# Gated FFN: seven-product (Winograd) form for three gate/up column blocks, with the transposes and the down projection regrouped by output half

A Trainium2 kernel in Tile, reviewed for correctness before it was run.

## The reference

~~~python
import math
import jax, jax.numpy as jnp
from jax import lax
import numpy as np
D_MODEL = 2048
BATCH = 1
SEQ = 256
DEPTH = 1
HY_WIDTH = D_MODEL // 2
HY_ORDER = 2
HY_SHORT_CONV = 3
HY_EMB_DIM = 33
HY_FILTER_HIDDEN = 64
HY_FAST_DECAY_PCT = 0.3
HY_SLOW_DECAY_PCT = 1.5
HY_DECAY_TARGET = 1e-2
HY_MIN_DECAY = math.log(HY_DECAY_TARGET) / HY_SLOW_DECAY_PCT
HY_MAX_DECAY = math.log(HY_DECAY_TARGET) / HY_FAST_DECAY_PCT
CF_WIDTH = D_MODEL // 2
CF_KERNEL = 31
FFN_HIDDEN = -(-8 * D_MODEL // (3 * 256)) * 256
N_IN = 3 * HY_WIDTH + 2 * CF_WIDTH + 2 * D_MODEL
EPS = 1e-6
kernel_name = "hyena_conformer_gated_hybrid_block"
def rms_norm(x, g):
    xf = x.astype(jnp.float32)
    y = xf * lax.rsqrt(jnp.mean(xf * xf, axis=-1, keepdims=True) + EPS)
    return (y * g.astype(jnp.float32)).astype(x.dtype)
def layer_norm(x, g, b):
    xf = x.astype(jnp.float32)
    mu = jnp.mean(xf, axis=-1, keepdims=True)
    var = jnp.mean(jnp.square(xf - mu), axis=-1, keepdims=True)
    y = (xf - mu) * lax.rsqrt(var + EPS)
    return (y * g.astype(jnp.float32) + b.astype(jnp.float32)).astype(x.dtype)
def depthwise_conv(u, w, b):
    pad = w.shape[0] // 2
    y = lax.conv_general_dilated(
        u, w[:, None, :].astype(u.dtype), window_strides=(1,), padding=[(pad, pad)],
        dimension_numbers=("NWC", "WIO", "NWC"), feature_group_count=u.shape[-1])
    return y + b.astype(u.dtype)
def hyena_filters_freq(L, w1, b1, fr1, w2, b2, fr2, w3):
    f32 = jnp.float32
    t = jnp.linspace(0.0, 1.0, L, dtype=f32)[:, None]
    bands = (HY_EMB_DIM - 1) // 2
    w = 2.0 * math.pi * jnp.arange(L, dtype=f32)[:, None] / L
    f = jnp.linspace(1e-4, bands - 1, bands, dtype=f32)[None, :]
    z = jnp.concatenate([t, jnp.cos(f * w), -jnp.sin(f * w)], axis=-1)
    h = jnp.sin(fr1.astype(f32) * (z @ w1.astype(f32) + b1.astype(f32)))
    h = jnp.sin(fr2.astype(f32) * (h @ w2.astype(f32) + b2.astype(f32)))
    k = (h @ w3.astype(f32)).reshape(L, HY_ORDER, 2, HY_WIDTH)
    deltas = jnp.linspace(HY_MIN_DECAY, HY_MAX_DECAY, HY_WIDTH, dtype=f32)
    k = k * jnp.exp(-t * jnp.abs(deltas))[:, None, None, :]
    k_fwd = k[:, :, 0]
    k_bwd = k[1:, :, 1]
    l1 = jnp.sum(jnp.abs(k_fwd), axis=0) + jnp.sum(jnp.abs(k_bwd), axis=0)
    two_sided = jnp.concatenate(
        [k_fwd, jnp.zeros((1, HY_ORDER, HY_WIDTH), f32), k_bwd[::-1]], axis=0) / l1
    return jnp.fft.rfft(two_sided, axis=0)
def fft_long_conv(u, kf, bias):
    L = u.shape[1]
    uf32 = u.astype(jnp.float32)
    uf = jnp.fft.rfft(uf32, n=2 * L, axis=1)
    y = jnp.fft.irfft(uf * kf[None], n=2 * L, axis=1)[:, :L]
    return (y + uf32 * bias.astype(jnp.float32)).astype(u.dtype)
def setup_inputs(seed: int = 0) -> dict:
    key = jax.random.key(seed)
    ks = jax.random.split(key, 26)
    f32 = jnp.float32
    def nrm(k, shape, scale):
        return jax.random.normal(k, (DEPTH,) + shape, f32) * scale
    def gain(k, shape):
        return 1.0 + nrm(k, shape, 0.01)
    return {
        "x": jax.random.normal(ks[0], (BATCH, SEQ, D_MODEL), f32),
        "mix_pre_g": gain(ks[1], (D_MODEL,)),
        "w_in": nrm(ks[2], (D_MODEL, N_IN), D_MODEL ** -0.5),
        "hy_conv_w": nrm(ks[3], (HY_SHORT_CONV, 3 * HY_WIDTH), HY_SHORT_CONV ** -0.5),
        "hy_conv_b": nrm(ks[4], (3 * HY_WIDTH,), 0.01),
        "hy_filt_w1": nrm(ks[5], (HY_EMB_DIM, HY_FILTER_HIDDEN), HY_EMB_DIM ** -0.5),
        "hy_filt_b1": nrm(ks[6], (HY_FILTER_HIDDEN,), 0.01),
        "hy_filt_fr1": gain(ks[7], (HY_FILTER_HIDDEN,)),
        "hy_filt_w2": nrm(ks[8], (HY_FILTER_HIDDEN, HY_FILTER_HIDDEN), HY_FILTER_HIDDEN ** -0.5),
        "hy_filt_b2": nrm(ks[9], (HY_FILTER_HIDDEN,), 0.01),
        "hy_filt_fr2": gain(ks[10], (HY_FILTER_HIDDEN,)),
        "hy_filt_w3": nrm(ks[11], (HY_FILTER_HIDDEN, HY_ORDER * 2 * HY_WIDTH), HY_FILTER_HIDDEN ** -0.5),
        "hy_bias": nrm(ks[12], (HY_ORDER, HY_WIDTH), 1.0),
        "hy_proj": nrm(ks[13], (HY_WIDTH, D_MODEL), HY_WIDTH ** -0.5),
        "cf_dw_w": nrm(ks[14], (CF_KERNEL, CF_WIDTH), CF_KERNEL ** -0.5),
        "cf_dw_b": nrm(ks[15], (CF_WIDTH,), 0.01),
        "cf_ln_g": gain(ks[16], (CF_WIDTH,)),
        "cf_ln_b": nrm(ks[17], (CF_WIDTH,), 0.01),
        "cf_proj": nrm(ks[18], (CF_WIDTH, D_MODEL), CF_WIDTH ** -0.5),
        "w_out": nrm(ks[19], (D_MODEL, D_MODEL), D_MODEL ** -0.5),
        "mix_post_g": gain(ks[20], (D_MODEL,)),
        "ffn_pre_g": gain(ks[21], (D_MODEL,)),
        "ffn_w_gu": nrm(ks[22], (D_MODEL, 2 * FFN_HIDDEN), D_MODEL ** -0.5),
        "ffn_w_down": nrm(ks[23], (FFN_HIDDEN, D_MODEL), FFN_HIDDEN ** -0.5),
        "ffn_post_g": gain(ks[24], (D_MODEL,)),
    }
def reference(x, mix_pre_g, w_in, hy_conv_w, hy_conv_b, hy_filt_w1, hy_filt_b1, hy_filt_fr1,
              hy_filt_w2, hy_filt_b2, hy_filt_fr2, hy_filt_w3, hy_bias, hy_proj,
              cf_dw_w, cf_dw_b, cf_ln_g, cf_ln_b, cf_proj, w_out, mix_post_g,
              ffn_pre_g, ffn_w_gu, ffn_w_down, ffn_post_g):
    L = x.shape[1]
    s1 = 3 * HY_WIDTH
    s2 = s1 + CF_WIDTH
    s3 = s2 + CF_WIDTH
    s4 = s3 + D_MODEL
    for l in range(DEPTH):
        h = rms_norm(x, mix_pre_g[l])
        proj = h @ w_in[l]
        hy_in, cf_a, cf_b = proj[..., :s1], proj[..., s1:s2], proj[..., s2:s3]
        gate_a, gate_b = proj[..., s3:s4], proj[..., s4:]
        hy_in = depthwise_conv(hy_in, hy_conv_w[l], hy_conv_b[l])
        v, x1, x2 = jnp.split(hy_in, 3, axis=-1)
        kf = hyena_filters_freq(L, hy_filt_w1[l], hy_filt_b1[l], hy_filt_fr1[l],
                                hy_filt_w2[l], hy_filt_b2[l], hy_filt_fr2[l], hy_filt_w3[l])
        z = x1 * fft_long_conv(v, kf[:, 0], hy_bias[l, 0])
        y_a = x2 * fft_long_conv(z, kf[:, 1], hy_bias[l, 1])
        u = cf_a * jax.nn.sigmoid(cf_b)
        u = depthwise_conv(u, cf_dw_w[l], cf_dw_b[l])
        y_b = jax.nn.silu(layer_norm(u, cf_ln_g[l], cf_ln_b[l]))
        merged = (jax.nn.sigmoid(gate_a) * (y_a @ hy_proj[l])
                  + jax.nn.sigmoid(gate_b) * (y_b @ cf_proj[l]))
        x = x + rms_norm(merged @ w_out[l], mix_post_g[l])
        h = rms_norm(x, ffn_pre_g[l])
        gu = h @ ffn_w_gu[l]
        gate, up = gu[..., :FFN_HIDDEN], gu[..., FFN_HIDDEN:]
        x = x + rms_norm((jax.nn.silu(gate) * up) @ ffn_w_down[l], ffn_post_g[l])
    return x
_first_inputs = setup_inputs
def setup_inputs(seed=0):
    import zlib
    import numpy as np
    out = dict(_first_inputs(seed))
    spreads = {}
    factors = {'mix_pre_g': 4.05,
     'hy_conv_b': 4.175,
     'hy_filt_b1': 8.0,
     'hy_filt_fr1': 8.0,
     'hy_filt_b2': 8.0,
     'hy_filt_fr2': 31.537,
     'cf_dw_b': 48.856,
     'cf_ln_g': 64.0,
     'cf_ln_b': 64.0,
     'mix_post_g': 32.348,
     'ffn_pre_g': 34.497,
     'ffn_post_g': 60.419}
    for name, (base, spread) in spreads.items():
        noise = np.random.default_rng([zlib.crc32(name.encode()), seed]).standard_normal(out[name].shape)
        drawn = base * np.exp(spread * noise) if base else spread * noise
        out[name] = __import__('jax').numpy.asarray(drawn.astype(out[name].dtype))
    for name, factor in factors.items():
        out[name] = (out[name] * factor).astype(out[name].dtype)
    return out
_narrow_inputs = setup_inputs
def setup_inputs(seed=0):
    out = dict(_narrow_inputs(seed))
    wider = {'cf_ln_g': 7.63,
     'cf_ln_b': 7.63,
     'mix_post_g': 4.85,
     'ffn_pre_g': 4.99,
     'ffn_post_g': 7.23}
    for name, times in wider.items():
        mean = out[name].mean()
        out[name] = (mean + times * (out[name] - mean)).astype(out[name].dtype)
    return out
_drawn_inputs = setup_inputs
def setup_inputs(seed=0):
    import zlib
    import numpy as np
    out = dict(_drawn_inputs(seed))
    spreads = {}
    factors = {'hy_conv_b': 2.673}
    for name, (base, spread) in spreads.items():
        noise = np.random.default_rng([zlib.crc32(name.encode()), seed]).standard_normal(out[name].shape)
        drawn = base * np.exp(spread * noise) if base else spread * noise
        out[name] = __import__('jax').numpy.asarray(drawn.astype(out[name].dtype))
    for name, factor in factors.items():
        out[name] = (out[name] * factor).astype(out[name].dtype)
    return out
~~~

## The kernel before

This version passed the check below.

Parts that the change does not touch are left out, as marked.

~~~python
import math
from collections import deque
from contextlib import ExitStack
import numpy as np
import concourse.bass as bass
import concourse.tile as tile
from concourse import mybir
from concourse._compat import with_exitstack
F32 = mybir.dt.float32
F32R = mybir.dt.float32r
I32 = mybir.dt.int32
AF = mybir.ActivationFunctionType
ALU = mybir.AluOpType
AX = mybir.AxisListType
P = 128
T = 256
D = 2048
HW = 1024
NORD = 2
EMB = 33
FH = 64
CW = 1024
TAPS = 31
FFN = 5632
EPS = 1e-6
KT = D // P
G_MIX, CONV_W, CONV_B, HBIAS, LN_G, LN_B, G_FFN, NPV = 0, 16, 88, 112, 128, 136, 144, 160
MAGIC = 12582912.0
TWO_PI = 2.0 * math.pi
PI_LO = 3.1415925
def _cut(v, bits):
    m, e = np.frexp(np.float64(v))
    return float(np.ldexp(np.floor(m * 2.0**bits) / 2.0**bits, e))
C1 = _cut(TWO_PI, 8)
C2 = _cut(TWO_PI - C1, 11)
C3 = float(np.float32(TWO_PI - C1 - C2))
SQ_SCALE = 1.0 / 64.0
assert SQ_SCALE**2 == 0.5 / D
RSQRT_SEED = float(0x5F3759DF - 0x400000 - 0x80000000)
@with_exitstack
def block_kernel(ctx: ExitStack, tc: tile.TileContext, a: dict, out: bass.AP):
    nc = tc.nc
    const = ctx.enter_context(tc.tile_pool(name="const", bufs=1))
    big = ctx.enter_context(tc.tile_pool(name="big", bufs=35))
    wp = ctx.enter_context(tc.tile_pool(name="wp", bufs=3))
    small = ctx.enter_context(tc.tile_pool(name="small", bufs=2))
    psm = ctx.enter_context(tc.tile_pool(name="psm", bufs=4, space=bass.MemoryType.PSUM))
    psa = ctx.enter_context(tc.tile_pool(name="psa", bufs=4, space=bass.MemoryType.PSUM))
    uid = [0]
    def nm(base):
        uid[0] += 1
        return f"{base}_{uid[0]}"
    def slot(shape, dt=F32):
        return big.tile(shape, dt, tag="big", name=nm("big"))
    def aux():
        return psa.tile([P, 512], F32, tag="aux", name=nm("aux"))
    def t5(shape, dt=F32):
        return small.tile(shape, dt, tag="t5", name=nm("t5"), bufs=8)
    def sm(shape, tag, dt=F32, bufs=None):
        return small.tile(shape, dt, tag=tag, name=nm(tag), bufs=bufs)
    def mm(o, lhsT, rhs, start, stop):
        return nc.tensor.matmul(o, lhsT, rhs, start=start, stop=stop, skip_group_check=True)
    queue = []
    side = []
    done = set()
    debt = [0.0]
    def push(gen, front=False):
        queue.insert(0 if front else len(queue), gen)
        return gen
    def step(g):
        try:
            return next(g)
        except StopIteration:
            queue.remove(g)
            return None
    def pump(budget):
        debt[0] = max(debt[0] - budget, -budget)
        window = 2
        i = 0
        for g in list(queue):
            if g in side:
                i += 1
                if i > window:
                    break
            while debt[0] < 0:
                c = step(g)
                if c is None:
# ... lines 88 to 90 left out
    def hold(n):
        while spare_t5[0] < n:
            yield None
        spare_t5[0] -= n
    def release(n):
        spare_t5[0] += n
    def drain(gens):
        gens = list(gens)
        while any(g in queue for g in gens):
            for g in [g for g in queue if g in gens]:
                step(g)
    def token_slots():
        return [[slot([P, 1024]) for _ in range(2)] for _ in range(2)]
    def load_tokens(dst, src):
        for c in range(2):
            for t in range(2):
                nc.sync.dma_start(
                    dst[t][c], src[t * P:(t + 1) * P, c * 1024:(c + 1) * 1024])
    early, latest = [], []
    def early_weights(g, parts):
        if g == len(early):
            early.append(wp.tile([P, 2, 512], F32, tag="raw", name=nm("raw"), bufs=4))
        for k in parts:
            nc.sync.dma_start(
                early[g][:, k], a["w_in0"][g, :, k])
    def load_xT(lo, hi):
        nc.sync.dma_start(xT[lo // 4][:, lo % 4:lo % 4 + hi - lo, :], a["xT"][:, lo:hi, :])
    zeros = slot([P, 512], F32R)
    nc.gpsimd.memset(zeros.bitcast(F32), 0.0)
# ... lines 120 to 128 left out
    fp = const.tile([P, 4], F32, name="fp")
    ident = const.tile([P, P], F32, name="ident")
    pv = const.tile([P, NPV], F32, name="pv")
# ... lines 132 to 142 left out
    ones = const.tile([P, P], F32, name="ones")
    nc.gpsimd.memset(ones, 1.0)
    ones_r = const.tile([FH, P], F32R, name="ones_r")
# ... lines 146 to 164 left out
    act_chain, dve_chain = Chain(nc.scalar), Chain(nc.vector)
    def rsqrt(dst, h, n, tag):
        y = sm([P, n], tag + "y")
        nc.vector.tensor_scalar(y.bitcast(I32), h.bitcast(I32), 1, None, op0=ALU.arith_shift_right)
        nc.vector.tensor_scalar(
            y.bitcast(I32), y.bitcast(I32), -1.0, RSQRT_SEED, op0=ALU.mult, op1=ALU.add)
        for it in range(3):
# ... lines 172 to 175 left out
            else:
                nc.vector.tensor_tensor(out=t, in0=y, in1=y, op=ALU.mult)
                nc.vector.tensor_tensor(out=t, in0=t, in1=h, op=ALU.mult)
            o = dst if it == 2 else sm([P, n], tag + "y")
            nc.vector.scalar_tensor_tensor(
                out=o, in0=t, scalar=-1.5, in1=y, op0=ALU.add, op1=ALU.mult)
            y = o
    def rms_rstd(dst, ss, tag):
        h = sm([P, 1], tag + "h")
        m = ss.shape[1]
        nc.vector.tensor_reduce(out=h, in_=ss[:, 0:m - 1], axis=AX.X, op=ALU.add)
        nc.vector.tensor_scalar(
            h, h, ss[:, m - 1:m], 0.5 * EPS, op0=ALU.add, op1=ALU.add)
        rsqrt(dst, h, 1, tag)
    def late_rstd(dst, ss, tag):
        V, S = in_order(nc.vector), in_order(nc.scalar)
# ... lines 192 to 195 left out
        def rest():
            S.activation(y, ss[:, m - 1:m], AF.Sqrt, bias=hp, scale=2.0)
            V.tensor_scalar(nh, hp, -0.5, ss[:, m - 1:m], op0=ALU.mult, op1=ALU.subtract)
            V.reciprocal(y, y)
            V.scalar_tensor_tensor(
                out=t, in0=y, scalar=y, in1=nh, op0=ALU.mult, op1=ALU.mult)
            V.scalar_tensor_tensor(
                out=dst, in0=t, scalar=1.5, in1=y, op0=ALU.add, op1=ALU.mult)
        return rest
    def half_mean_square(src, col):
        return nc.scalar.activation(
            t5([P, 512]), src, AF.Square, scale=SQ_SCALE, accum_out=col)
    def kept_half_mean_square(src, col):
        tc.keep_in_program_order(half_mean_square(src, col))
    direct = nc.scalar, nc.vector
    def split_group(src, spare=False, on=direct):
        if early:
            latest[:] = early[:1]
            return split_raw(early.pop(0), on=on, parts=len(early) == 3)
        raw = wp.tile([P, 2, 512], F32, tag="raw", name=nm("raw"), bufs=4)
        nc.sync.dma_start(raw, src)
        latest[:] = [raw]
        return split_raw(raw, spare, on)
    def split_raw(raw, spare=False, on=direct, parts=False):
        if spare:
            hi, lo = slot([P, 2, 512], F32R), slot([P, 2, 512], F32R)
        else:
            hi = wp.tile([P, 2, 512], F32R, tag="hi", name=nm("hi"))
            lo = wp.tile([P, 2, 512], F32R, tag="lo", name=nm("lo"))
        S, V = on
        for k in range(2) if parts else (slice(0, 2),):
            S.copy(hi[:, k], raw[:, k])
            V.tensor_tensor(out=lo[:, k], in0=raw[:, k], in1=hi[:, k], op=ALU.subtract)
        return hi, lo
    def first_chunk(act, budget, turn):
        ps = [psm.tile([P, 2, T], F32, tag="main", name=nm("main")) for _ in range(2)]
        kept = tc.keep_in_program_order
        groups = KT // 2
        ahead = deque()
        def split(g):
            ahead.append(split_group(a["w_in0"][g], on=(act_chain, dve_chain)))
        turn(0)
        keep_warm(4, zeros[:, 0:P], zeros)
        split(0)
        for g in range(groups):
            if g + 1 < groups:
                turn(g + 1)
                split(g + 1)
            hi, lo = ahead.popleft()
            for k in range(2):
                for c in range(4):
                    o = ps[c // 2][:, c % 2, :]
                    for s in range(2):
                        kept(mm(o, hi[:, k, c * P:(c + 1) * P], act[g][:, k, s, :],
                                g == 0 and k == 0 and s == 0 and c % 2 == 0, False))
            for k in range(2):
                for c in range(4):
                    kept(mm(ps[c // 2][:, c % 2, :], lo[:, k, c * P:(c + 1) * P],
                            act[g][:, k, 0, :], False, g == groups - 1 and k == 1))
            pump(budget)
        return ps
    def half_chunk(w, act, budget):
        ps = [psm.tile([P, 2, T], F32, tag="main", name=nm("main")) for _ in range(2)]
        groups = w.shape[0]
        for g in range(groups):
            hi, lo = (v.rearrange("p k n -> p (k n)").rearrange("p (k n) -> p k n", n=256)
                      for v in split_group(
                          w[g].rearrange("p k n -> p (k n)").rearrange("p (k n) -> p k n", n=512)))
            for k in range(4):
                for c in range(2):
                    mm(ps[c], hi[:, k, c * P:(c + 1) * P], act[2 * g + k // 2][:, k % 2],
                       g == 0 and k == 0, False)
            for k in range(4):
                for c in range(2):
                    mm(ps[c][:, 1, :], lo[:, k, c * P:(c + 1) * P],
                       act[2 * g + k // 2][:, k % 2, 0, :], False, g == groups - 1 and k == 3)
            pump(budget)
        return ps
    def chunk_as(w, act, budget):
        ps = [psm.tile([P, 512], F32, tag="main", name=nm("main")) for _ in range(2)]
        tokens = slice(0, P), slice(P, T)
        groups = w.shape[0]
        for g in range(groups):
            hi, lo = split_group(w[g])
            for k in range(2):
                for t in range(2):
                    for s in range(2):
                        mm(ps[t], act[g][:, k, s, tokens[t]], hi[:, k, :],
                           g == 0 and k == 0 and s == 0, False)
            for k in range(2):
                for t in range(2):
                    mm(ps[t], act[g][:, k, 0, tokens[t]], lo[:, k, :],
                       False, g == groups - 1 and k == 1)
            pump(budget)
        return ps
    def join(ps, dst):
        for c in range(2):
            nc.scalar.copy(dst[:, c, :], ps[c][:, 1, :])
            nc.vector.tensor_tensor(
                out=dst[:, c, :], in0=ps[c][:, 0, :], in1=dst[:, c, :], op=ALU.add)
    def product_as(w, nkt, act, budget, late, done):
        ps = [[], []]
        first = 4
        groups = [(kt, hf) for hf in range(2) for kt in range(first)]
        last = nkt - late // 2
        groups += [(kt, hf) for kt in range(first, last) for hf in range(2)]
        groups += [(kt, hf) for hf in range(2) for kt in range(last, nkt)]
        def mms(kt, hf, t, hi, lo):
            av = act[kt // 2][:, kt % 2, :, t * P:(t + 1) * P]
            for j in range(2):
                o = ps[t][2 * hf + j]
                mm(o, av[:, 0, :], hi[:, j, :], kt == 0, False)
                mm(o, av[:, 1, :], hi[:, j, :], False, False)
            for j in range(2):
                mm(ps[t][2 * hf + j], av[:, 0, :], lo[:, j, :], False, kt == nkt - 1)
        held = []
        before_chunk()
        for i, (kt, hf) in enumerate(groups):
            if kt == 0:
                if hf:
                    drain(list(evac))
                    evac.clear()
                ps[0] += [aux() for _ in range(2)]
                ps[1] += [psm.tile([P, 512], F32, tag="main", name=nm("main")) for _ in range(2)]
            ahead = i >= len(groups) - late
            hi, lo = split_group(
                w[kt * P:(kt + 1) * P, hf * 1024:(hf + 1) * 1024].rearrange(
                    "p (j n) -> p j n", n=512), ahead)
            if ahead:
                held.append((kt, hf, hi, lo))
            else:
                for t in range(2):
                    mms(kt, hf, t, hi, lo)
                pump(budget)
        for t in range(2):
            for n in range(4):
                for kt, hf, hi, lo in held:
                    if hf == n // 2:
                        av = act[kt // 2][:, kt % 2, :, t * P:(t + 1) * P]
                        mm(ps[t][n], av[:, 0, :], hi[:, n % 2, :], False, False)
                        mm(ps[t][n], av[:, 1, :], hi[:, n % 2, :], False, False)
                        mm(ps[t][n], av[:, 0, :], lo[:, n % 2, :], False, kt == nkt - 1)
                done(t, n, ps[t][n])
    hT = [slot([P, 2, 2, T], F32R) for _ in range(8)]
    def split_x(kp):
        if kp == 5:
            load_xT(12, 16)
            nc.sync.dma_start(ident, a["ident"])
        src = xT[kp // 2][:, kp % 2 * 2:kp % 2 * 2 + 2, :]
        g = [pv[:, G_MIX + 2 * kp + k:G_MIX + 2 * kp + k + 1] for k in range(2)]
        for k in range(2):
            act_chain.activation(hT[kp][:, k, 0, :], src[:, k, :], AF.Identity, scale=g[k])
        for k in range(2):
            dve_chain.scalar_tensor_tensor(
                out=hT[kp][:, k, 1, :], in0=src[:, k, :], scalar=g[k], in1=hT[kp][:, k, 0, :],
                op0=ALU.mult, op1=ALU.subtract)
    def per_token(dst, rstd, psb):
        for t in range(2):
            dg = sm([P, P], "diag")
            nc.vector.tensor_scalar(dg, ident, rstd[:, t:t + 1], None, op0=ALU.mult)
            nc.tensor.matmul(psb[:, t * P:(t + 1) * P], ones, dg, start=t == 0, stop=True,
                             skip_group_check=True)
        nc.scalar.copy(dst[:, 0, :], psb[:, 0:T])
    ssx = sm([P, 2, 4], "ssx", bufs=1)
    rstd_x = sm([P, 2], "rstdx", bufs=1)
    rX = const.tile([P, 1, T], F32, name="rX")
    def x_norm():
        yield None
        for c in range(4):
            xs = slot([P, 2, 512])
            nc.sync.dma_start(
                xs, a["xm"][:, c * 512:(c + 1) * 512].rearrange("(t p) n -> p t n", p=P))
            for _ in range(2):
# ... lines 369 to 374 left out
        yield None
        per_token(rX, rstd_x, aux())
        done.add("x_norm")
    x_normed = push(x_norm())
    rX = rX.broadcast_to([P, 2, T])
    scr = slot([P, 4, T])
    h2s = const.tile([P, T], F32R, name="h2s")
    def sin_layer(dst, ps, np_, col):
        u, k = scr[:np_, 0, :], scr[:np_, 1, :]
        nc.vector.tensor_scalar(
            u, ps, fp[:np_, col:col + 1], fp[:np_, col + 1:col + 2], op0=ALU.add, op1=ALU.mult)
        nc.vector.tensor_scalar(k, u, 1.0 / TWO_PI, MAGIC, op0=ALU.mult, op1=ALU.add)
        nc.vector.tensor_scalar(k, k, MAGIC, None, op0=ALU.subtract)
        for c in (C1, C2, C3):
            nc.vector.scalar_tensor_tensor(
                out=u, in0=k, scalar=-c, in1=u, op0=ALU.mult, op1=ALU.add)
        nc.vector.tensor_scalar(u, u, PI_LO, -PI_LO, op0=ALU.min, op1=ALU.max)
        nc.scalar.activation(dst, u, AF.Sin)
    def filter_mlp():
        for _ in range(9):
            yield None
        nc.sync.dma_start(zT, a["zT"])
        nc.sync.dma_start(w1, a["w1"])
        nc.sync.dma_start(fp, a["fp"])
        for i in range(2):
            nc.sync.dma_start(w2d[:, i * FH:(i + 1) * FH], a["w2"])
        yield None
        ps = aux()
        tc.keep_in_program_order(nc.tensor.matmul(ps[:FH, :T], w1, zT, start=True, stop=True))
        h1 = scr[:FH, 2, :]
        sin_layer(h1, ps[:FH, :T], FH, 0)
        yield 1.9
        for _ in range(4):
            yield None
        ps = aux()
        tc.keep_in_program_order(nc.tensor.matmul(ps[:, :T], w2d, h1, start=True, stop=True))
        h2 = scr[:, 3, :]
        sin_layer(h2, ps[:, :T], P, 2)
        nc.scalar.copy(h2s, h2)
        nc.vector.tensor_tensor(out=h2s[FH:], in0=h2[FH:], in1=h2s[FH:], op=ALU.subtract)
        done.add("mlp")
        yield 2.2
    dec = [slot([P, 2, 512]) for _ in range(2)]
    taps = const.tile([96, 2, 2, P], F32R, name="taps")
# ... lines 419 to 421 left out
    def load_constants():
        loads = [(7, filt, a["filt"]), (8, fwd, a["fwd"])]
        loads += [(2, inv[i], a["inv"][:, :, i]) for i in range(2)] + [(2, taps, a["taps"])]
        for wait, dst, src in loads:
            for _ in range(wait):
                yield None
            tc.keep_in_program_order(
                nc.gpsimd.tensor_copy(sm([P, 1], "gate"), latest[0][:, 0, 0:1]))
            tc.keep_in_program_order(nc.gpsimd.dma_start(dst, src))
    push(load_constants())
    G = {}
    il1 = const.tile([P, NORD, HW // P], F32, name="il1")
    def filter_unit(o, hf):
# ... lines 435 to 439 left out
        raw = wp.tile([P, 2, 512], F32, tag="raw", name=nm("raw"), bufs=4)
# ... lines 441 to 561 left out
    def hyena(o, hf, u, mul, emit):
# ... lines 563 to 599 left out
        done.add((o, hf))
    def conv3(ps, dst, q, hf, halves, joined=True):
        while "x_norm" not in done:
            yield None
# ... lines 604 to 632 left out
    evac = deque()
    def after_chunk(gen):
        evac.append(push(gen, front=True))
    def before_chunk():
# ... lines 637 to 671 left out
    rows = rstd_x[:, 0:1], rstd_x[:, 1:2]
    def sigmoid(ps, d, scale):
        for t in range(2):
            nc.scalar.activation(d[:, t], ps[t], AF.Sigmoid, scale=scale[t])
        yield 0.1
    def glu_by(ps, d, scale):
        for t in range(2):
            nc.vector.scalar_tensor_tensor(
# ... lines 680 to 689 left out
    def conformer(hf):
# ... lines 691 to 720 left out
        if not yt:
            yt.extend(slot([P, CW]) for _ in range(2))
        nc.vector.tensor_tensor(out=yt[0][:, cs], in0=ev, in1=od, op=ALU.add)
        nc.vector.tensor_tensor(out=yt[1][:, cs], in0=ev, in1=od, op=ALU.subtract)
        yield 1.2
        for t in range(2):
            nc.vector.bn_stats(out=stats[:, t, hf, :], in_=yt[t][:, cs])
        yield 1.2
        done.add(("cf", hf))
    def layer_norm():
        while ("cf", 0) not in done or ("cf", 1) not in done:
            yield None
        kept = tc.keep_in_program_order
        S, V = in_order(nc.scalar), in_order(nc.vector)
# ... lines 735 to 741 left out
        for t in range(2):
            V.tensor_scalar(
                yt[t], yt[t], mv[:, t, 0:1], rstd_c[:, t:t + 1],
                op0=ALU.subtract, op1=ALU.mult)
            yield 0.8
        yield None
        yield from hold(3)
        for cp in range(4):
            ps = aux().rearrange("p (c t) -> p c t", t=T)
            for cc in range(2):
                c = 2 * cp + cc
                for t in range(2):
                    kept(nc.tensor.transpose(
                        ps[:, cc, t * P:(t + 1) * P], yt[t][:, c * P:(c + 1) * P], ident))
            sg = t5([P, 2, T])
            lin = t5([P, 2, T])
            yield None
            for cc in range(2):
                c = 2 * cp + cc
                g, b = pv[:, LN_G + c:LN_G + c + 1], pv[:, LN_B + c:LN_B + c + 1]
                S.activation(sg[:, cc, :], ps[:, cc, :], AF.Sigmoid, bias=b, scale=g)
                V.tensor_scalar(lin[:, cc, :], ps[:, cc, :], g, b, op0=ALU.mult, op1=ALU.add)
            yield 1.1
            yb = t5([P, 2, T])
            V.tensor_tensor(out=yb, in0=lin, in1=sg, op=ALU.mult)
            d = slot([P, 2, 2, T], F32R)
            ybT.append(d)
            S.copy(d[:, :, 0, :], yb)
            V.tensor_tensor(out=d[:, :, 1, :], in0=yb, in1=d[:, :, 0, :], op=ALU.subtract)
            yield 1.4
        release(3)
    w_as = a["w_as"]
    for hf in range(2):
        sg = slot([P, 2, 512])
        before_chunk()
        after_chunk(sigmoid(chunk_as(w_as[2 + hf], hT, 1.4), sg, rows))
        before_chunk()
        after_chunk(glu_by(chunk_as(w_as[hf], hT, 1.4), sg, rows))
        u.append(sg)
        side.append(push(conformer(hf)))
    side.append(push(layer_norm()))
    mT = []
    def merge(ps, sb, acc, dst):
        for t in range(2):
            nc.vector.tensor_tensor(out=sb[:, t], in0=ps[t], in1=sb[:, t], op=ALU.mult)
            nc.vector.tensor_tensor(out=sb[:, t], in0=sb[:, t], in1=acc[:, t], op=ALU.add)
            yield 1.4
        for i in range(2):
            tr = aux().rearrange("p (c t) -> p c t", t=T)
            for c in range(2):
                for t in range(2):
                    f = (2 * i + c) * P
                    to = slice(0, P) if t == 0 else slice(T - 1, P - 1, -1)
                    nc.tensor.transpose(tr[:, c, to], sb[:, t, f:f + P], ident)
            d = dst[i]
            nc.scalar.copy(d[:, :, 0, :], tr)
            nc.vector.tensor_tensor(out=d[:, :, 1, :], in0=tr, in1=d[:, :, 0, :], op=ALU.subtract)
            yield 0.7
    gates = []
    for n in range(8):
        before_chunk()
        gates.append(slot([P, 2, 512]))
        after_chunk(sigmoid(chunk_as(w_as[4 + n], hT, 1.4), gates[n], rows))
    drain(side[:-3])
    for n in range(4):
        before_chunk()
        after_chunk(scale_by(chunk_as(a["hy_proj"][n], yaT, 1.35), gates[n]))
    drain(side)
    for n in range(4):
        before_chunk()
        mT.extend(slot([P, 2, 2, T], F32R) for _ in range(2))
        after_chunk(merge(chunk_as(a["cf_proj"][n], ybT, 1.35), gates[4 + n], gates[n], mT[-2:]))
    def piece(v, t, n):
        return v[t][n // 2][:, (n % 2) * 512:(n % 2 + 1) * 512]
    def post_norm(w, nkt, act, gname, tag, budget, late, finish, between=None):
        pg = [slot([P, 1024]) for _ in range(2)]
        for c in range(2):
            nc.sync.dma_start(
                pg[c], a[gname][:, c * 1024:(c + 1) * 1024].broadcast_to([P, 1024]))
        og = [[slot([P, 1024]) for _ in range(2)] for _ in range(2)]
        ss = sm([P, 2, 4], tag + "ss", bufs=1)
        rstd = sm([P, 2], tag + "r", bufs=1)
        V = in_order(nc.vector)
        rest = []
        def done(t, n, ps):
            def gained():
                V.tensor_tensor(
                    out=piece(og, t, n), in0=ps,
                    in1=pg[n // 2][:, (n % 2) * 512:(n % 2 + 1) * 512], op=ALU.mult)
            kept_half_mean_square(ps, ss[:, t, n:n + 1])
            if n < 3:
                gained()
            if n == 2:
                rest.append(late_rstd(rstd[:, t:t + 1], ss[:, t, :], f"{tag}{t}"))
            if t and between:
                between(n)
            if n == 3:
                rest[t]()
                finish(t, og, rstd[:, t:t + 1], gained)
        product_as(w, nkt, act, budget, late, done)
    xr = token_slots()
    load_tokens(xr, a["x"])
    ss2 = sm([P, 2, 4], "ss2", bufs=1)
    rstd2 = sm([P, 2], "rstd2", bufs=1)
    h2T = [slot([P, 2, 2, T], F32R) for _ in range(8)]
    second, turned = [], []
    def residual(t, og, rstd, kp):
        c = slice(kp % 4 * 256, kp % 4 * 256 + 256)
        xp = xr[t][kp // 4][:, c]
        tc.keep_in_program_order(nc.vector.scalar_tensor_tensor(
            out=xp, in0=og[t][kp // 4][:, c], scalar=rstd, in1=xp, op0=ALU.mult, op1=ALU.add))
    def turn(t, kps):
        S, V = in_order(nc.scalar), in_order(nc.vector)
        tokens = slice(t * P, (t + 1) * P)
        ps = aux().rearrange("p (k q t) -> p k q t", k=2, t=P)
        for i, kp in enumerate(kps):
            for q in range(2):
                c = kp % 4 * 256 + q * P
                tr = nc.tensor.transpose(
                    ps[:, i, q, :], xr[t][kp // 4][:, c:c + P], ident)
                if q == 0:
                    tc.keep_in_program_order(tr)
        parts = [(i, kp, q, pv[:, G_FFN + 2 * kp + q:G_FFN + 2 * kp + q + 1])
                 for i, kp in enumerate(kps) for q in range(2)]
        for i, kp, q, g in parts:
            turned.append(S.activation(
                h2T[kp][:, q, 0, tokens], ps[:, i, q], AF.Identity, scale=g))
        for i, kp, q, g in parts:
            V.scalar_tensor_tensor(
                out=h2T[kp][:, q, 1, tokens], in0=ps[:, i, q], scalar=g,
                in1=h2T[kp][:, q, 0, tokens], op0=ALU.mult, op1=ALU.subtract)
    def finish_mixer(t, og, rstd, last):
        if t == 0:
            last()
            for kp in range(8):
                residual(t, og, rstd, kp)
        else:
            second.append((og, rstd, last))
    def turn_first(n):
        for i in {1: (0, 1), 2: (2,)}.get(n, ()):
            turn(0, (2 * i, 2 * i + 1))
    def turn_second(kp):
# ... lines 884 to 890 left out
        if kp + 2 < 8:
            residual(1, og, rstd, kp + 2)
    post_norm(a["w_out"], KT, mT, "mix_post_g", "po", 1.3, 8, finish_mixer, turn_first)
    def h_norm():
        for t in range(2):
            for n in range(4):
                yield None
                with tc.issue_after(turned[-1].ins):
                    half_mean_square(piece(xr, t, n), ss2[:, t, n:n + 1])
            rms_rstd(rstd2[:, t:t + 1], ss2[:, t, :], f"pf{t}")
        done.add("h_norm")
    def first_gate(w, budget):
        ps = [psm.tile([P, 512], F32, tag="main", name=nm("main")) for _ in range(2)]
        on = (in_order(nc.scalar), in_order(nc.vector))
        groups = KT // 2
        parts = [split_group(w[g]) for g in range(3)]
        def mms(g, t, ks=(0, 1)):
            hi, lo = parts[g]
            for k in ks:
                av = h2T[g][:, k, :, t * P:(t + 1) * P]
                for s, m in ((0, hi), (1, hi), (0, lo)):
                    tc.keep_in_program_order(mm(
                        ps[t], av[:, s], m[:, k, :], (g, k, s) == (0, 0, 0) and m is hi,
                        (g, k) == (groups - 1, 1) and m is lo))
        def ahead(g):
            if g < groups:
                parts.append(split_group(w[g], g < 6, on))
        mms(0, 0)
        mms(1, 0)
        mms(2, 0, (0,))
        turn_second(0)
        mms(2, 0, (1,))
        turn_second(1)
        ahead(3)
        mms(0, 1)
        for g in range(2, groups):
            turn_second(g)
            ahead(g + 2)
            if g == 3:
                turn(0, (6, 7))
            mms(g - 1, 1)
            if g + 1 < groups:
                mms(g + 1, 0)
            pump(budget)
        mms(groups - 1, 1)
        return ps
    hid = []
    def silu(ps, sg):
        if "h_norm" not in done:
            yield from h_norm()
        for t in range(2):
            nc.scalar.activation(sg[:, t], ps[t], AF.Silu, scale=rstd2[:, t:t + 1])
        yield 0.1
    def glu(ps, sg, dst):
        yield from glu_by(ps, sg, (rstd2[:, 0:1], rstd2[:, 1:2]))
        for i in range(2):
            tr = aux().rearrange("p (c t) -> p c t", t=T)
            for c in range(2):
                for t in range(2):
                    f = (2 * i + c) * P
                    nc.tensor.transpose(tr[:, c, t * P:(t + 1) * P], sg[:, t, f:f + P], ident)
            d = dst[i]
            nc.scalar.copy(d[:, :, 0, :], tr)
            nc.vector.tensor_tensor(out=d[:, :, 1, :], in0=tr, in1=d[:, :, 0, :], op=ALU.subtract)
            yield 0.7
    w_gu = a["w_gu"]
    for n in range(FFN // 512):
        before_chunk()
        sg = slot([P, 2, 512])
        after_chunk(silu(first_gate(w_gu[0], 1.2) if n == 0 else chunk_as(w_gu[n], h2T, 1.2), sg))
        before_chunk()
        ps = chunk_as(w_gu[FFN // 512 + n], h2T, 1.2)
        hid.extend(slot([P, 2, 2, T], F32R) for _ in range(2))
        after_chunk(glu(ps, sg, hid[-2:]))
    def finish_block(t, og, rstd, last):
        for lo, hi in ((0, 512), (512, 1024), (1024, 1536), (1536, 1792), (1792, 2048)):
            c = slice(lo % 1024, lo % 1024 + hi - lo)
            xp = xr[t][lo // 1024][:, c]
            if lo == 1024:
                last()
            tc.keep_in_program_order(nc.vector.scalar_tensor_tensor(
                out=xp, in0=og[t][lo // 1024][:, c], scalar=rstd, in1=xp,
                op0=ALU.mult, op1=ALU.add))
            nc.sync.dma_start(out[t * P:(t + 1) * P, lo:hi], xp)
    post_norm(a["w_down"], FFN // P, hid, "ffn_post_g", "pd", 1.3, 8, finish_block)
def _hi_lo(c):
    def r12(v):
        m, e = np.frexp(v)
        return np.ldexp(np.rint(m * 4096.0) / 4096.0, e)
    h = r12(c)
    return h.astype(np.float32), r12(c - h).astype(np.float32)
def _constants():
    f32 = np.float32
    t = np.linspace(0.0, 1.0, T, dtype=f32)[:, None]
    bands = (EMB - 1) // 2
    w = (f32(2.0 * math.pi) * np.arange(T, dtype=f32)[:, None] / f32(T)).astype(f32)
    f = np.linspace(1e-4, bands - 1, bands, dtype=f32)[None, :]
    fw = (f * w).astype(f32)
    z = np.concatenate([t, np.cos(fw), -np.sin(fw)], axis=-1).astype(f32)
    perm = np.concatenate([np.arange(0, T, 2), np.arange(1, T, 2)])
    lo, hi = math.log(1e-2) / 1.5, math.log(1e-2) / 0.3
    deltas = np.abs(np.linspace(lo, hi, HW, dtype=f32))
    decay = np.exp((-t * deltas).astype(f32)).astype(f32)
    omega = np.pi * (2 * np.arange(T, dtype=np.float64) + 1) / (2 * T)
    freq = np.stack([omega[:P], omega[T - 1:P - 1:-1]])
    tau = (T - 1) / 2.0 - np.arange(T, dtype=np.float64)
# ... lines 997 to 1006 left out
    ang = lag[:, None, None] * freq[None]
    th, tl = _hi_lo(np.stack([np.cos(ang), -np.sin(ang)], 1))
    taps = np.zeros((96, 2, 2, P), f32)
    taps[0:TAPS], taps[32:32 + TAPS], taps[64:64 + TAPS] = th, th, tl
    return {
        "zT": np.ascontiguousarray(z[perm].T),
        "dec": np.ascontiguousarray(decay.reshape(P, 2, HW)),
        "fwd": np.ascontiguousarray(fwd.transpose(1, 0, 2, 3, 4)),
        "inv": np.ascontiguousarray(inv.transpose(1, 0, 2, 3, 4)),
        "filt": np.ascontiguousarray(filt.transpose(1, 0, 2, 3, 4)),
        "taps": taps,
        "ident": np.eye(P, dtype=f32),
    }
def _layout(i):
    def cols(v):
        v = np.asarray(v)
        return v.reshape(-1, P).T
    def tiled(w, kts, n):
        k, m = w.shape
        return w.reshape(k // (P * kts), kts, P, m // n, n).transpose(3, 0, 2, 1, 4)
    w_in = np.asarray(i["w_in"][0])
    x = np.asarray(i["x"][0])
    xm = np.concatenate([x[:P], x[:P - 1:-1]])
    arrays = {
        "x": x, "xm": xm,
        "xT": xm.T.reshape(KT, P, T).transpose(1, 0, 2), "w_in0": tiled(w_in[:, :512], 2, 512)[0], "w_in": tiled(w_in[:, 512:3 * HW], 4, 256), "w_as": tiled(w_in[:, 3 * HW:], 2, 512),
        "hy_proj": tiled(np.asarray(i["hy_proj"][0]), 2, 512),
        "cf_proj": tiled(np.asarray(i["cf_proj"][0]), 2, 512), "w_out": i["w_out"][0],
        "w_gu": tiled(np.asarray(i["ffn_w_gu"][0]), 2, 512),
        "w_down": i["ffn_w_down"][0], "w1": i["hy_filt_w1"][0], "w2": i["hy_filt_w2"][0],
        "w3": i["hy_filt_w3"][0], "cf_dw_w": i["cf_dw_w"][0], "cf_dw_b": i["cf_dw_b"],
        "mix_post_g": i["mix_post_g"], "ffn_post_g": i["ffn_post_g"],
        "pv": np.concatenate([cols(i[k][0]) for k in (
            "mix_pre_g", "hy_conv_w", "hy_conv_b", "hy_bias", "cf_ln_g", "cf_ln_b",
            "ffn_pre_g")], axis=1),
        "fp": np.concatenate([np.stack([np.asarray(i[k][0]) for k in (
            "hy_filt_b1", "hy_filt_fr1", "hy_filt_b2", "hy_filt_fr2")], 1)] * 2, axis=0),
    }
    return {k: np.ascontiguousarray(v) for k, v in arrays.items()}
def kernel(**inputs):
    import concourse.bacc as _bacc
    from concourse.bass_utils import run_bass_kernel_spmd as _run
    nc = _bacc.Bacc("TRN2", target_bir_lowering=False, num_devices=1)
    feed = {**_layout(inputs), **_constants()}
    arrays, args = {}, {}
    for name, v in feed.items():
        arrays[f"in_{name}_dram"] = v
        args[name] = nc.dram_tensor(
            f"in_{name}_dram", v.shape, mybir.dt.from_np(v.dtype), kind="ExternalInput").ap()
    o = nc.dram_tensor("out_0_dram", (T, D), F32, kind="ExternalOutput").ap()
    with tile.TileContext(nc, schedule_with_timeline_sim=True) as tc:
        block_kernel(tc, args, o)
    r = _run(nc, [arrays], core_ids=[0])
    return r.results[0]["out_0_dram"].reshape(1, T, D)
~~~

## The change

Three of the eleven 512-wide gate/up column pairs are computed as a 2x2 block product with seven half-size products instead of eight. The blocks are token half by alternate K-tile on one side and alternate K-tile by gate/up on the other. The host lays out the weight quadrants in `w_st`. Token sums are formed and split once, and the seven products are fed in small steps between the groups of the ordinary chunks. The gated hidden values stay untransposed in one slot per block, and the down projection transposes them just ahead of use while it works through one output half, then the other.

~~~diff
--- before.py
+++ after.py
@@ -21,8 +21,9 @@
 FH = 64
 CW = 1024
 TAPS = 31
 FFN = 5632
+SEVENS = 3
 EPS = 1e-6
 KT = D // P
 G_MIX, CONV_W, CONV_B, HBIAS, LN_G, LN_B, G_FFN, NPV = 0, 16, 88, 112, 128, 136, 144, 160
 MAGIC = 12582912.0
@@ -270,8 +271,12 @@
                     mm(ps[c][:, 1, :], lo[:, k, c * P:(c + 1) * P],
                        act[2 * g + k // 2][:, k % 2, 0, :], False, g == groups - 1 and k == 3)
             pump(budget)
         return ps
+    ticks = []
+    def tick():
+        if ticks:
+            ticks[0]()
     def chunk_as(w, act, budget):
         ps = [psm.tile([P, 512], F32, tag="main", name=nm("main")) for _ in range(2)]
         tokens = slice(0, P), slice(P, T)
         groups = w.shape[0]
@@ -286,8 +291,9 @@
                 for t in range(2):
                     mm(ps[t], act[g][:, k, 0, tokens[t]], lo[:, k, :],
                        False, g == groups - 1 and k == 1)
             pump(budget)
+            tick()
         return ps
     def join(ps, dst):
         for c in range(2):
             nc.scalar.copy(dst[:, c, :], ps[c][:, 1, :])
@@ -335,8 +341,44 @@
                         mm(ps[t][n], av[:, 0, :], hi[:, n % 2, :], False, False)
                         mm(ps[t][n], av[:, 1, :], hi[:, n % 2, :], False, False)
                         mm(ps[t][n], av[:, 0, :], lo[:, n % 2, :], False, kt == nkt - 1)
                 done(t, n, ps[t][n])
+    def product_halves(w, nkt, act, budget, late, done):
+        finished = deque()
+        for hf in range(2):
+            ps = [[(aux() if hf else psm.tile([P, 512], F32, tag="main", name=nm("main")))
+                   for _ in range(2)] for _ in range(2)]
+            held = []
+            for kt in range(nkt):
+                if not hf and kt % 4 == 0:
+                    hid = act(kt // 4)
+                ahead = hf and kt >= nkt - late
+                hi, lo = split_group(
+                    w[kt * P:(kt + 1) * P, hf * 1024:(hf + 1) * 1024].rearrange(
+                        "p (j n) -> p j n", n=512), ahead)
+                if ahead:
+                    held.append((kt, hi, lo))
+                    continue
+                for t in range(2):
+                    av = hid[kt // 2][:, kt % 2, :, t * P:(t + 1) * P]
+                    for j in range(2):
+                        mm(ps[t][j], av[:, 0, :], hi[:, j, :], kt == 0, False)
+                        mm(ps[t][j], av[:, 1, :], hi[:, j, :], False, False)
+                    for j in range(2):
+                        mm(ps[t][j], av[:, 0, :], lo[:, j, :], False, kt == nkt - 1)
+                pump(budget)
+                if hf and kt and finished:
+                    done(*finished.popleft())
+            if not hf:
+                finished.extend((t, j, ps[t][j]) for t in range(2) for j in range(2))
+        for t in range(2):
+            for j in range(2):
+                for kt, hi, lo in held:
+                    av = hid[kt // 2][:, kt % 2, :, t * P:(t + 1) * P]
+                    mm(ps[t][j], av[:, 0, :], hi[:, j, :], False, False)
+                    mm(ps[t][j], av[:, 1, :], hi[:, j, :], False, False)
+                    mm(ps[t][j], av[:, 0, :], lo[:, j, :], False, kt == nkt - 1)
+                done(t, 2 + j, ps[t][j])
     hT = [slot([P, 2, 2, T], F32R) for _ in range(8)]
     def split_x(kp):
         if kp == 5:
             load_xT(12, 16)
@@ -812,9 +854,9 @@
         mT.extend(slot([P, 2, 2, T], F32R) for _ in range(2))
         after_chunk(merge(chunk_as(a["cf_proj"][n], ybT, 1.35), gates[4 + n], gates[n], mT[-2:]))
     def piece(v, t, n):
         return v[t][n // 2][:, (n % 2) * 512:(n % 2 + 1) * 512]
-    def post_norm(w, nkt, act, gname, tag, budget, late, finish, between=None):
+    def post_norm(w, nkt, act, gname, tag, budget, late, finish, between=None, product=product_as):
         pg = [slot([P, 1024]) for _ in range(2)]
         for c in range(2):
             nc.sync.dma_start(
                 pg[c], a[gname][:, c * 1024:(c + 1) * 1024].broadcast_to([P, 1024]))
@@ -837,9 +879,9 @@
                 between(n)
             if n == 3:
                 rest[t]()
                 finish(t, og, rstd[:, t:t + 1], gained)
-        product_as(w, nkt, act, budget, late, done)
+        product(w, nkt, act, budget, late, done)
     xr = token_slots()
     load_tokens(xr, a["x"])
     ss2 = sm([P, 2, 4], "ss2", bufs=1)
     rstd2 = sm([P, 2], "rstd2", bufs=1)
@@ -933,17 +975,17 @@
                 mms(g + 1, 0)
             pump(budget)
         mms(groups - 1, 1)
         return ps
+    gated = [None] * (FFN // 512)
     hid = []
     def silu(ps, sg):
         if "h_norm" not in done:
             yield from h_norm()
         for t in range(2):
             nc.scalar.activation(sg[:, t], ps[t], AF.Silu, scale=rstd2[:, t:t + 1])
         yield 0.1
-    def glu(ps, sg, dst):
-        yield from glu_by(ps, sg, (rstd2[:, 0:1], rstd2[:, 1:2]))
+    def to_hid(sg, dst):
         for i in range(2):
             tr = aux().rearrange("p (c t) -> p c t", t=T)
             for c in range(2):
                 for t in range(2):
@@ -952,17 +994,151 @@
             d = dst[i]
             nc.scalar.copy(d[:, :, 0, :], tr)
             nc.vector.tensor_tensor(out=d[:, :, 1, :], in0=tr, in1=d[:, :, 0, :], op=ALU.subtract)
             yield 0.7
+    turning = deque()
+    def make_hid(c):
+        def begin(c):
+            if len(hid) == 2 * c and c < len(gated):
+                hid.extend(slot([P, 2, 2, T], F32R) for _ in range(2))
+                turning.append(push(to_hid(gated[c], hid[-2:]), front=not c))
+        begin(c)
+        drain(list(turning))
+        turning.clear()
+        if c == len(gated) - 2:
+            drain(list(evac))
+            evac.clear()
+        begin(c + 1)
+        return hid
+    sums, ends = [], []
+    def sums_of_tokens():
+        for m in range(4):
+            f, r = slot([P, 2, 2, T]), slot([P, 4, 2, P])
+            sh, sl = slot([P, 4, 2, P], F32R), slot([P, 4, 2, P], F32R)
+            for j in range(2):
+                h = h2T[2 * m + j]
+                nc.vector.tensor_tensor(
+                    out=f[:, j], in0=h[:, :, 0, :], in1=h[:, :, 1, :], op=ALU.add)
+            yield 1.4
+            a11, a12, a21, a22 = (
+                f[:, :, k, t * P:(t + 1) * P] for t in range(2) for k in range(2))
+            for o, x, y, op in ((0, a21, a22, ALU.add), (1, r[:, 0], a11, ALU.subtract),
+                                (2, a11, a21, ALU.subtract), (3, a12, r[:, 1], ALU.subtract)):
+                nc.vector.tensor_tensor(out=r[:, o], in0=x, in1=y, op=op)
+            yield 1.7
+            nc.scalar.copy(sh, r)
+            nc.vector.tensor_tensor(out=sl, in0=r, in1=sh, op=ALU.subtract)
+            sums.append((sh, sl))
+            yield 1.2
+    def seven(i, v):
+        def load(q, m):
+            r = slot([P, 2, 512])
+            nc.sync.dma_start(r, a["w_st"][i, q, m])
+            return r
+        def token(k, t):
+            return lambda m, j, s: h2T[2 * m + j][:, k, s, t * P:(t + 1) * P]
+        def total(o):
+            return lambda m, j, s: sums[m][s][:, o - 1, j, :]
+        def product(o, of, m, parts):
+            hi, lo = parts
+            for j in range(2):
+                for n, (s, w) in enumerate(((0, hi), (1, hi), (0, lo))):
+                    mm(o, of(m, j, s), w[:, j, :], (m, j, n) == (0, 0, 0), (m, j, n) == (3, 1, 2))
+        def less(out, x, y):
+            nc.vector.tensor_tensor(out=out, in0=x, in1=y, op=ALU.subtract)
+        def add(out, x, y):
+            nc.vector.tensor_tensor(out=out, in0=x, in1=y, op=ALU.add)
+        def first_out(p5, p1, u5, u1):
+            nc.scalar.copy(u5, p5)
+            nc.scalar.copy(u1, p1)
+            yield 0.1
+        def second_out(p6, p3, p7, u5, u1, u3, c12):
+            add(u3, p6, u1)
+            add(c12, u3, u5)
+            yield 1.4
+            add(c12, p3, c12)
+            add(u3, p7, u3)
+            yield 1.4
+            add(u5, u3, u5)
+            yield 0.7
+        def last_out(p4, p2, c22, c11, c21, c12):
+            add(c11, p2, c11)
+            add(c21, p4, c21)
+            yield 1.4
+            for t, (g, u) in enumerate(((c11, c12), (c21, c22))):
+                nc.scalar.activation(v[:, t], g, AF.Silu, scale=rstd2[:, t:t + 1])
+                nc.vector.scalar_tensor_tensor(
+                    out=v[:, t], in0=u, scalar=rstd2[:, t:t + 1], in1=v[:, t],
+                    op0=ALU.mult, op1=ALU.mult)
+                yield 0.7
+        out = None
+        def emptied(gen):
+            return [push(gen, front=True)]
+        u5, u1, u3, c12 = (t5([P, 512]) for _ in range(4))
+        tt = []
+        p5, p1 = aux(), aux()
+        for m in range(4):
+            b11, b12 = load(0, m), load(1, m)
+            w1 = split_raw(b11)
+            tt.append(slot([P, 2, 512]))
+            less(tt[m], b12, b11)
+            wt = split_raw(tt[m])
+            product(p1, token(0, 0), m, w1)
+            product(p5, total(1), m, wt)
+            yield
+        out = emptied(first_out(p5, p1, u5, u1))
+        for m in range(4):
+            b22, b12 = load(3, m), load(1, m)
+            w3 = split_raw(b22)
+            if m == 0:
+                drain(out)
+                p6, p3, p7 = aux(), aux(), aux()
+            product(p3, total(4), m, w3)
+            less(b12, b22, b12)
+            product(p7, total(3), m, split_raw(b12))
+            less(tt[m], b22, tt[m])
+            product(p6, total(2), m, split_raw(tt[m]))
+            yield
+        out = emptied(second_out(p6, p3, p7, u5, u1, u3, c12))
+        for m in range(4):
+            b21 = load(2, m)
+            if m == 0:
+                drain(out)
+                p2, p4 = aux(), aux()
+            product(p2, token(1, 0), m, split_raw(b21))
+            less(tt[m], b21, tt[m])
+            product(p4, token(1, 1), m, split_raw(tt[m]))
+            yield
+        ends.extend(emptied(last_out(p4, p2, u5, u1, u3, c12)))
+    def sevens():
+        for i in range(SEVENS):
+            while len(sums) < 4 or "h_norm" not in done:
+                yield
+            gated[i + 1] = slot([P, 2, 512])
+            yield from seven(i, gated[i + 1])
+    steps = sevens()
+    count = [0]
+    def advance():
+        count[0] += 1
+        if count[0] % 2 == 0:
+            next(steps, None)
     w_gu = a["w_gu"]
     for n in range(FFN // 512):
+        if 0 < n <= SEVENS:
+            continue
         before_chunk()
-        sg = slot([P, 2, 512])
+        gated[n] = sg = slot([P, 2, 512])
         after_chunk(silu(first_gate(w_gu[0], 1.2) if n == 0 else chunk_as(w_gu[n], h2T, 1.2), sg))
+        if n == 0:
+            push(sums_of_tokens())
+            ticks.append(advance)
         before_chunk()
-        ps = chunk_as(w_gu[FFN // 512 + n], h2T, 1.2)
-        hid.extend(slot([P, 2, 2, T], F32R) for _ in range(2))
-        after_chunk(glu(ps, sg, hid[-2:]))
+        after_chunk(glu_by(
+            chunk_as(w_gu[FFN // 512 + n], h2T, 1.2), sg, (rstd2[:, 0:1], rstd2[:, 1:2])))
+    ticks.clear()
+    for _ in steps:
+        pump(1.2)
+    drain(ends)
     def finish_block(t, og, rstd, last):
         for lo, hi in ((0, 512), (512, 1024), (1024, 1536), (1536, 1792), (1792, 2048)):
             c = slice(lo % 1024, lo % 1024 + hi - lo)
             xp = xr[t][lo // 1024][:, c]
@@ -971,9 +1147,10 @@
             tc.keep_in_program_order(nc.vector.scalar_tensor_tensor(
                 out=xp, in0=og[t][lo // 1024][:, c], scalar=rstd, in1=xp,
                 op0=ALU.mult, op1=ALU.add))
             nc.sync.dma_start(out[t * P:(t + 1) * P, lo:hi], xp)
-    post_norm(a["w_down"], FFN // P, hid, "ffn_post_g", "pd", 1.3, 8, finish_block)
+    post_norm(a["w_down"], FFN // P, make_hid, "ffn_post_g", "pd", 1.3, 4, finish_block,
+              product=product_halves)
 def _hi_lo(c):
     def r12(v):
         m, e = np.frexp(v)
         return np.ldexp(np.rint(m * 4096.0) / 4096.0, e)
@@ -1024,16 +1201,20 @@
     def tiled(w, kts, n):
         k, m = w.shape
         return w.reshape(k // (P * kts), kts, P, m // n, n).transpose(3, 0, 2, 1, 4)
     w_in = np.asarray(i["w_in"][0])
+    def quadrants(w):
+        v = w.reshape(4, 2, 2, P, 2, FFN // 512, 512)[..., 1:1 + SEVENS, :]
+        v = v.transpose(5, 2, 4, 0, 3, 1, 6)
+        return v.reshape(SEVENS, 4, 4, P, 2, 512)
     x = np.asarray(i["x"][0])
     xm = np.concatenate([x[:P], x[:P - 1:-1]])
     arrays = {
         "x": x, "xm": xm,
         "xT": xm.T.reshape(KT, P, T).transpose(1, 0, 2), "w_in0": tiled(w_in[:, :512], 2, 512)[0], "w_in": tiled(w_in[:, 512:3 * HW], 4, 256), "w_as": tiled(w_in[:, 3 * HW:], 2, 512),
         "hy_proj": tiled(np.asarray(i["hy_proj"][0]), 2, 512),
         "cf_proj": tiled(np.asarray(i["cf_proj"][0]), 2, 512), "w_out": i["w_out"][0],
-        "w_gu": tiled(np.asarray(i["ffn_w_gu"][0]), 2, 512),
+        "w_st": quadrants(np.asarray(i["ffn_w_gu"][0])), "w_gu": tiled(np.asarray(i["ffn_w_gu"][0]), 2, 512),
         "w_down": i["ffn_w_down"][0], "w1": i["hy_filt_w1"][0], "w2": i["hy_filt_w2"][0],
         "w3": i["hy_filt_w3"][0], "cf_dw_w": i["cf_dw_w"][0], "cf_dw_b": i["cf_dw_b"],
         "mix_post_g": i["mix_post_g"], "ffn_post_g": i["ffn_post_g"],
         "pv": np.concatenate([cols(i[k][0]) for k in (
~~~

## The check

The check is the build for the chip, then a run in the instruction-level simulator with its race detector on. The run must end, and the outputs must be finite and agree with the reference within bounds. The ways it can end:

A. it passes
B. a data race: two accesses to the same memory (SBUF, PSUM or DRAM) that nothing orders, a PSUM bank conflict among them
C. a semaphore race: a wait that different increments can meet, or an increment or clear that is not ordered with a wait and can change what the wait sees
D. deadlock or hang: instructions wait on each other for ever, whether the build finds the cycle, the simulator stops, or the run times out
E. NaN or inf turns up in an output or on the way
F. wrong values: finite, but they differ from the reference by more than the check allows
G. a read of memory that was never written or still holds another tile's data, or an access out of bounds
H. the build refuses the kernel: no space, an operand or instruction that the hardware rules do not allow, or a check of the builder such as low-precision accumulation
I. the chip stops the program with an error

## The review, before the run

**Algebra.** `token(k, t)` is A(t+1, k+1). `r` holds S1 = A21+A22, S2 = S1−A11, S3 = A11−A21 and S4 = A12−S2. `tt` becomes T1 = B12−B11, then T2 = B22−T1, then B21−T2, which is −T4. Therefore `add(c21, p4, c21)` correctly gives U3−P4. `second_out` gives U2, U4, C12, U3 and C22 in that order. `last_out` pairs (C11, C12) and (C21, C22), which is gate and up for each token half.

**Layout.** `quadrants` maps a K row to (m, j, k, p), so `h2T[2*m+j][:, k]` matches `w[:, j, :]`. Index q = 2k + (gate or up) agrees with loads 0 to 3. Columns `1:1 + SEVENS` match `gated[i + 1]` and the skipped n.

**PSUM flags.** Each product owns one whole aux bank. It has one start at `(0, 0, 0)` and one stop at `(3, 1, 2)`. The held tail in `product_halves` stops at kt 43.

**Aux banks (4).** p5 and p1 take 2. `drain(out)` emits their copies before p6, p3 and p7 take 3, and drains again before p2 and p4. The next block's p5 and p1 may overlap p2 and p4, for 4 in total. `last_out` costs 2.8 and has eight pumps before the next three banks are needed. `to_hid` uses aux only in the first output half, and all of it is emitted before the second half takes four.

**t5 (8).** Each block uses four, so two overlapping blocks use eight.

**Big slots (35).** The sums finish in the second ticked chunk, so the first block starts near tick 16. Each block takes 12 steps of two ticks, and the third ends near tick 88 of 120. Its worst point is the end of phase 1 and the start of phase 2:
- xr 4 and h2T 8
- gated 7 (0, 4–7, 1, 2)
- sums 8 and tt 4
- raw loads 2

That is 33. The sums are released through phase 2, before the eighth gated tile is written. `gated[3]` takes its slot only in `last_out`. In the down projection 22 hid, 4 xr, 2 pg and 2 og make 30. The eight spare split tiles arrive when only two hid tiles remain.

**hi/lo (3 each).** At most two of each are alive in one step (`w1`, `wt`).

**Emission order.** `sevens` waits for four sums and `h_norm`. Each silu is emitted early in its up chunk, or by the drain before the next chunk. `drain(ends)` precedes `make_hid`. The last ordinary block's `glu_by` is drained at `c == len(gated) - 2`, before `begin(10)` reads it.

**Least trusted: main PSUM banks at the start of `product_halves`.** It takes four `main` tiles without `before_chunk()`, while the last up chunk's `glu_by` still owns two. In code order the third first write would need a fifth bank. The two gating operations are emitted by the pump just after those matmuls. They depend only on the finished up chunk, the silu output and `rstd2`. They are not first writes of a contested tag, and `glu_by` calls `nc.vector` with no order-keeping wrapper. The scheduler can run them and release the banks, so this costs a stall and forms no cycle.

**`done` order.** Calls arrive as (0,0), (0,1), (1,0), (1,1), then (0,2), (0,3), (1,2), (1,3). `rest[t]` is filled at n = 2 before its use at n = 3.

**Hardware rules.** Every vector operation has at most one PSUM input, and `sh`/`sl` are written as F32R. The [P,4,2,P] operands are contiguous.

**Numerics.** Token sums are rebuilt from hi+lo and split again, and every product keeps three terms. Rows have similar scale after the mixer's post-norm, so Winograd should cost only a small multiple of fp32 rounding.

Chances: A 0.83, B 0.01, C 0.01, D 0.06, E 0.01, F 0.04, G 0.01, H 0.02, I 0.01.

Forecast: A

## The result

The version passed the check. It also gave the right result on a Trainium2 chip.

## Why

The evidence is one pass in the simulator and one correct chip run. No variant with a part removed is shown, so every slip below is not run.

**Seven products.** The host order `transpose(5, 2, 4, 0, 3, 1, 6)` puts K-tile 4m+2j+k into block (m, j, k). `h2T[2 * m + j][:, k, s, ...]` picks the same tile on the activation side. Quadrant q is 2k plus 0 for gate or 1 for up.

`tt[m]` becomes B12−B11, then B22 minus that, then B21 minus that. The last value is the negative of the textbook T4, so `add(c21, p4, c21)` is right where the textbook subtracts. A `less` there, or reversed operands in the last `less(tt[m], b21, tt[m])`, would give finite but wrong gates for the second token half.

**Emission order of the combining steps.** `first_out` writes `u5` and `u1`; `second_out` and `last_out` each read or update tiles among `u5`, `u1`, `u3` and `c12` left by the one before. All three are pushed with `front=True`, so a later one would run ahead of an earlier one still in the queue. `drain(out)` at `m == 0` of phases two and three empties the earlier one before the next is pushed. Without it, the order would rest on the pump budget alone. A `second_out` emitted too early would read `u1` before its copy.

**Aux banks, four in all.** Within a block the counts are 2 (p5, p1), 3 (p6, p3, p7) and 2 (p2, p4). The next block's p5 and p1 may overlap p2 and p4, which makes 4. Transposes to `hid` would have competed for these banks, but they now happen in `make_hid`, after `drain(ends)`. They are all emitted in the first output half. The second half then takes all four aux banks.

**Main banks at the start of the down projection.** In code order, the last up chunk's two banks come first, and the `glu_by` that reads them is still queued. The four first writes of `product_halves` come next. The pump that emits `glu_by` follows them, unless the loop over `steps` has already pumped it.

Two banks are free once the last silu has read its pair, so the third first write waits for `glu_by`. `glu_by` needs only the finished up chunk, the silu result and `rstd2`. Its visible vector call has no order-keeping wrapper, so it may run ahead and free the bank. Had it needed the result of the matmul that waits, there would have been a cycle.

**Step count.** Fifteen `chunk_as` calls with eight groups each give 120 ticks and 60 advances. Three blocks need 36 steps after the sums are ready, and one more advance pushes the last `last_out`. `for _ in steps` finishes any remainder, and `drain(ends)` emits any `last_out` still queued before `gated[1]` to `gated[3]` are transposed.

**Hidden tiles.** `c < len(gated)` stops `begin(c + 1)` from indexing `gated[11]`. The drain of `evac` at `c == len(gated) - 2` comes before `begin(10)` reads the last ordinary block.

**SBUF slots, 35.** The review's peak is 33: xr 4, h2T 8, gated 7, sums 8, tt 4 and raw loads 2. The exact instant depends on the schedule. The pass shows that the slots suffice, but not by how many.

**Numerics.** Token sums are rebuilt from hi+lo and split again, and each product keeps three terms. The error margin is not shown, so the cost of the extra additions in accuracy is not settled.

## On a chip

The chip run gave the right result, so the simulator's pass left no fault that showed in that run. The PSUM page of the Trainium skill says that a group whose first matmul lacks `first_mm` accumulates onto whatever is in PSUM where an earlier matmul left the bit set, so these groups, whose banks earlier groups of this kernel have used and which are not zeroed first, need the start flag on their first matmul; in the new code `(m, j, n) == (0, 0, 0)` and `kt == 0` set it once per group, and each group has a bank to itself. How far the chip's numbers lie from the bound is not shown.

## The review in hindsight

The forecast was right. The step it trusted least was the main-bank overlap at the start of `product_halves`. The review counted that "the third first write would need a fifth bank" and then asked whether the holder's release depended on the waiter. It saw that `glu_by` depends only on earlier results and is not tied to program order, so no cycle forms.

Two points were thinner. The review treats `drain(out)` as a bank matter only: "`drain(out)` emits their copies before p6, p3 and p7 take 3". The same line also keeps `first_out` ahead of `second_out`, since both are pushed to the front of the queue. This did not change the verdict.

"Rows have similar scale after the mixer's post-norm" was asserted without a number. The pass is consistent with it, but shows no error size.

## What to carry to other kernels

When a fast matrix form replaces a plain product, write out each intermediate with its sign, and trace the host layout back to the K-tile that the other operand uses. When work is deferred through a queue that pushes to the front, find the line that empties an earlier stage before a later one is pushed. When a new section takes PSUM banks whose last readers come later in the code, check that those readers need nothing from the new section and are free to be reordered.
